# A change to a kernel

A Trainium2 kernel in raw Bass. Each change is traced through the code before it is run; then its result is given, and at the end why.

## The inputs

From the reference program:

~~~python
D_MODEL = 1024
BATCH = 1
SEQ = 256
DEPTH = 2
N_MEM = 256
RMS_EPS = 1e-6
MAX_POS_OFFSET = 1024
MASK_VALUE = -1e30
SSM_GROUPS = 32
SSM_GROUP_CH = 16
SSM_WIDTH = SSM_GROUPS * SSM_GROUP_CH
SSM_STATE = 64
MLA_HEADS = 8
MLA_Q_RANK = 512
MLA_KV_RANK = 256
MLA_NOPE = 64
MLA_ROPE = 32
MLA_V = 64
MLA_WIDTH = MLA_HEADS * MLA_V
ROPE_THETA = 10000.0
Q_BLOCK = 128
HG_HEADS = 4
HG_DK = 128
HG_DV = 128
HG_WIDTH = HG_HEADS * HG_DK
HG_CHUNK = 64
X_HEADS = 4
X_HEAD_DIM = 128
X_WIDTH = X_HEADS * X_HEAD_DIM
D_FF = -(-(8 * D_MODEL) // (3 * 256)) * 256
N_BRANCH = 3
IN_SPLITS = [SSM_WIDTH, MLA_Q_RANK, MLA_KV_RANK, MLA_ROPE,
             HG_HEADS * HG_DK, HG_HEADS * HG_DK, HG_HEADS * HG_DV, HG_HEADS * HG_DV,
             N_BRANCH * D_MODEL]
D_IN = sum(IN_SPLITS)
HEAD_DIM = 64
SWA_Q_HEADS = 8
SWA_KV_HEADS = 2
WINDOW = 128
BLOCK = 128
DIFF_HEADS = 4
DIFF_QK_DIM = 64
DIFF_V_DIM = 2 * DIFF_QK_DIM
D_FF_2 = ((8 * D_MODEL // 3 + 127) // 128) * 128
EPS = 1e-6
def setup_inputs(seed=0):
    out = dict(first_inputs(seed))
    for name, value in second_inputs(seed + 1).items():
        if name != "x":
            out[name + "_2"] = value
    return out
def setup_inputs(seed=0):
    import zlib
    import numpy as np
    out = dict(_drawn_inputs(seed))
    spreads = {}
    factors = {'ssm_lam_re': 8.0,
     'ssm_lam_im': 2.754,
     'ssm_b_re': 3.882,
     'ssm_b_im': 3.739,
     'ssm_c_re': 3.892,
     'ssm_c_im': 3.839,
     'ssm_log_step': 2.934,
     'mla_q_norm': 6.066,
     'norm_cross': 5.526,
     'norm_mem': 2.714,
     'qn_a_2': 8.0,
     'kn_a_2': 8.0,
     'sink_2': 8.0,
     'qn_b_2': 5.236,
     'kn_b_2': 5.571,
     'lk2_2': 3.676,
     'subln_2': 3.592,
     'g_ffn_2': 3.082,
     'conv_b_2': 4.446}
    for name, (base, spread) in spreads.items():
        noise = np.random.default_rng([zlib.crc32(name.encode()), seed]).standard_normal(out[name].shape)
        drawn = base * np.exp(spread * noise) if base else spread * noise
        out[name] = __import__('jax').numpy.asarray(drawn.astype(out[name].dtype))
    for name, factor in factors.items():
        out[name] = (out[name] * factor).astype(out[name].dtype)
    return out
~~~

## The kernel

This version passes the check below. Parts that the changes do not touch are left out, as marked.

~~~python
from contextlib import ExitStack
import numpy as np
import concourse.bass as bass
from concourse import mybir
ALU = mybir.AluOpType
ACT = mybir.ActivationFunctionType
F32 = mybir.dt.float32
F32R = mybir.dt.float32r
I32 = mybir.dt.int32
U8 = mybir.dt.uint8
AX_X = mybir.AxisListType.X
P = 128
S = 256
TT = S // P
DM = 1024
KT = DM // P
DEPTH = 2
# ... lines 18 to 21 left out
PAIRS = 16
# ... lines 23 to 37 left out
HSLOTS = 3
# ... lines 39 to 45 stand in the diff
        X = sb("X", [P, TT, DM])
        XN = sb("XN", [P, TT, DM])
        HTH = sb("HTH", [P, KT, S], F32R)
        HTL = sb("HTL", [P, KT, S], F32R)
        A = sb("A", [P, 6144])
        TB = sb("TB", [P, 8192])
# ... lines 52 to 58 left out
        PB = sb("PB", [P, 2048])
# ... lines 60 to 74 left out
        PAR = sb("PAR", [P, 432])
# ... lines 76 to 85 left out
        SST = sb("SST", [P, 14, 32])
# ... lines 87 to 104 left out
        sem = Sems()
        flat = lambda t: t[:, :, :].rearrange("p a b -> p (a b)")
        aff = A[:, 0:FT * S].rearrange("p (f t) -> p f t", t=S)
        gates = A[:, :].rearrange("p (t n) -> p t n", t=TT)
# ... lines 109 to 128 left out
        memX = TB[:, 2048:4096].rearrange("p (t n) -> p t n", t=TT)
        memSq = TB[:, 4096:6144].rearrange("p (t n) -> p t n", t=TT)
# ... lines 131 to 133 left out
        merged = XN
# ... lines 135 to 157 left out
        C3 = C2 + DEPTH * NR2
        CLS = C3 + 4 * PAIRS
# ... lines 160 to 173 left out
        group = {}
# ... lines 175 to 183 left out
        def ahead(name):
            upto = split_before[name]
            while (upto < len(splits) and upto < split_before[name] + AHEAD
                   and splits[upto][0] < chunk_before[name] + RSLOTS):
                upto += 1
            return upto
        def wait_full(eng, name, split_to=None):
            b, n = group[name]
            if split_to:
                split_to(ahead(name))
# ... lines 194 to 201 stand in the diff
        all_maps = [(tag, l, h) for l in range(DEPTH) for tag, n in (("mla", HEADS), ("cross", XH)) for h in range(n)]
# ... lines 203 to 220 left out
        def _(pe):
            done = {"n": 0}
            open_at = {}
            def begin(*name):
# ... lines 225 to 229 left out
                if use > 1:
                    pe.wait_ge(sem[f"bank_free{b}"], use - 1)
                return banks[b]
            def end(ins, *name):
                split_before[name] = len(splits)
                chunk_before[name] = len(chunks)
                ins.then_inc(sem[f"bank_full{group[name][0]}"], 1)
# ... lines 237 to 272 left out
            def token_out(tag, wname, l, act, K, c0, cols, low="dve", kstep=2):
                ps = [begin(*tag, tt) for tt in range(TT)]
                for k0 in range(0, K, kstep):
                    n, w = chunk(tag, rows(wname, l, k0, kstep, c0, cols), kstep, cols, low)
                    need_rows(act, k0 + kstep)
                    for tt in range(TT):
                        for k in range(kstep):
                            m = product(ps[tt][:, 0:cols], act, w,
                                        lambda a: a[:, k0 + k, tt * P:tt * P + P], lambda b: b[:, k, :],
                                        k0 + k == 0, k0 + k == K - 1)
                        if k0 + kstep == K:
                            end(m, *tag, tt)
                    if k0 + kstep == K:
                        release_with(n, (*tag, TT - 1))
                    else:
                        release(n, m)
# ... lines 289 to 440 left out
            for l in range(DEPTH):
# ... lines 442 to 448 stand in the diff
                    ssm_weights(0)
# ... lines 450 to 479 left out
                token_out(("uq", l, 0), "mla_w_uq", l, qlT, 4, 0, 512, low=None)
                token_out(("uq", l, 1), "mla_w_uq", l, qlT, 4, 512, 256, low=None)
# ... lines 482 to 503 stand in the diff
                freed("lev", l, 8, 0)
                for tt in range(TT):
                    freed("hi", l, tt)
                for tt in range(TT):
                    ps = begin("ho", l, tt)
                    for h in range(HGH):
                        m = pe.matmul(ps[:, h * P:h * P + P], hA[:, tt, h, :], HV[:, tt, h * P:h * P + P],
                                      start=(h == 0), stop=(tt == 0 and h == HGH - 1), skip_group_check=True)
                        if tt == 1:
# ... lines 513 to 524 stand in the diff
                        ps = begin(which, l, j)
# ... lines 526 to 559 left out
# ... lines 560 to 571 stand in the diff
                feature_out(("cq", l), "x_w_q", l, HT, KT, 0, 4)
# ... lines 573 to 576 left out
                for h in range(XH + 3):
                    if h < XH:
                        scores("cross", (l, h), cqT[:, h, :], ckT[:, h, :])
                    if 2 <= h < XH + 2:
                        pe.wait_ge(sem["probs"], probs_at["cross", l, h - 2])
                        probs_T("cross", (l, h - 2))
                    if h >= 3:
# ... lines 584 to 589 left out
                        end(m, "co", l, g)
# ... lines 591 to 597 stand in the diff
                def ffn(tag, wup, wdown, l):
# ... lines 599 to 621 left out
                    for k in range(FT):
# ... lines 623 to 634 left out
# ... lines 635 to 641 stand in the diff
# ... lines 642 to 654 left out
                for j in range(5):
                    token_out(("p2", l, j), "w_in_2", l, HT, KT, 512 * j, 512 if j < 4 else 256, low="pool")
                    if j == 2:
# ... lines 658 to 664 stand in the diff
# ... lines 665 to 685 left out
                    if i >= 3:
# ... lines 687 to 699 left out
                        elif h % 2 == 1:
# ... lines 701 to 703 left out
                            for tt in range(TT):
                                for kt in range(TT):
                                    m = pe.matmul(ps[:, tt * P:tt * P + P], pt[:, kt, tt * P:tt * P + P],
                                                  proj2[:, kt, 1792 + g * P:1792 + g * P + P],
# ... lines 708 to 714 stand in the diff
                for g in range(SWQ // 2):
                    freed("so", l, g)
# ... lines 717 to 728 stand in the diff
        def low_parts(eng, who, done, upto):
            for m in range(done[0], min(upto, len(splits))):
                n, low = splits[m]
# ... lines 732 to 741 left out
        def _(sp):
            sp.dma_start(X[:, :, :], T["x"][0].rearrange("(t p) n -> p t n", p=P)).then_inc(sem["x_rows"], 16)
# ... lines 744 to 779 left out
            for n, (name, srcs, k, cols) in enumerate(chunks):
# ... lines 781 to 790 left out
                dst = W[:, n % RSLOTS, 0:k * cols].rearrange("p (k n) -> p k n", k=k)
# ... lines 792 to 798 stand in the diff
# ... lines 799 to 801 left out
        def _(pool):
# ... lines 803 to 807 left out
            def signal(ins, name, value):
                ins.then_inc(sem[name], 1)
                pool.wait_ge(sem[name], value)
# ... lines 811 to 833 left out
            def tables(l):
                th = SST[:, 6, 16 * l:16 * l + 16]
                wait_full(pool, ("mla", "s", (l - 1, HEADS - 1)))
                wait_full(pool, ("ho", l - 1, 1))
# ... lines 838 to 845 left out
            def split_to(m):
                low_parts(pool, "pool", lows, m)
            def load_mem():
                pool.dma_start(memX, T["mem"][0].rearrange("(t p) n -> p t n", p=P)).then_inc(sem["mem_rows"], 16)
            nrm = 0
            for l in range(DEPTH):
                norm_rstd(nrm, halves=l > 0)
                nrm += 1
                if l == 0:
                    for j in range(ROPE // 2):
                        link(pool.memset(INVF1[:, j:j + 1], float(np.float32(THETA ** (-j / (ROPE // 2)) / (2 * np.pi)))))
# ... lines 857 to 884 stand in the diff
# ... lines 885 to 897 left out
            for l in range(DEPTH):
# ... lines 899 to 916 stand in the diff
# ... lines 917 to 920 left out
            def signal(ins, name, value):
                ins.then_inc(sem[name], 1)
                act.wait_ge(sem[name], value)
            def free_after(ins, *name):
                b, n = group[name]
                ins.then_inc(sem[f"bank_free{b}"], 1)
                act.wait_ge(sem[f"bank_free{b}"], n)
# ... lines 928 to 933 left out
            def split_to(upto):
                for m in range(highs[0], min(upto, len(splits))):
                    n, _ = splits[m]
                    width = chunks[n][2] * chunks[n][3]
                    act.wait_ge(sem[f"w_full{n % RSLOTS}"], raw_full(n))
                    if m >= HSLOTS:
                        s, v = split_release[m - HSLOTS]
                        act.wait_ge(sem[s], v)
                    signal(copy(WH[:, m % HSLOTS, 0:width], W[:, n % RSLOTS, 0:width]), "high", m + 1)
                highs[0] = max(highs[0], upto)
            def full(*name):
                wait_full(act, name, split_to)
            def norm_sums(n, src, squares=XN):
                for tt in range(TT):
                    ins = act.activation(squares[:, tt, :], src[:, tt, :], ACT.Square, accum_out=SSQ[:, n, tt:tt + 1])
                    if tt < TT - 1:
                        link(ins)
                signal(ins, "ssq", n + 1)
# ... lines 952 to 970 left out
            def evict(dst, *name, width=512, func=ACT.Copy, scale=1.0):
                full(*name)
                free_after(act.activation(dst, bank(name)[:, 0:width], func, scale=scale), *name)
# ... lines 974 to 986 left out
            def aff_high(tag, l):
                for k in range(FT):
# ... lines 989 to 992 left out
                    else:
                        act.wait_ge(*down_used(tag, l, k - KT))
# ... lines 995 to 1009 left out
            full("par")
# ... lines 1011 to 1018 stand in the diff
# ... lines 1019 to 1044 left out
            for l in range(DEPTH):
# ... lines 1046 to 1048 left out
                norm_cols(nrm, "norm_mix", l)
# ... lines 1050 to 1056 stand in the diff
                    ssm_weights(0)
                    evict(PAR[:, C2:C3], "par2", width=DEPTH * NR2)
# ... lines 1059 to 1089 left out
                for half in range(2):
                    for tt in range(TT):
# ... lines 1092 to 1097 left out
                        free_after(copy(vt, ps[:, :, NOPE:P], HRSTD[:, 0, 2 + tt:3 + tt]), *name)
# ... lines 1099 to 1105 stand in the diff
                    if i >= 3:
                        full("lev", l, i - 2, 1)
                    dst = hL[i % 2].rearrange("p h (n e m) -> p (h n) e m", e=2, m=m)
                    src = hD.rearrange("p h (n e m) -> p (h n) e m", e=2, m=m)
                    link(act.activation(dst[:, :, 1, :], src[:, :, 1, :], ACT.Exp))
                    signal(act.activation(dst[:, :, 0, :], src[:, :, 0, :], ACT.Exp, scale=-1.0), "level_exp", 8 * l + i)
# ... lines 1112 to 1114 left out
                if l == 1:
                    for tt in range(TT):
                        for h in range(2):
                            full("ffd", l - 1, tt, h)
                gate(0)
# ... lines 1120 to 1132 stand in the diff
                            wait_freed(act, ("y", l, q))
                            signal(act.activation(UT[:, q, :], UT[:, q, :], ACT.Gelu_apprx_tanh), "y_ready", 4 * l + q + 1)
                    gate(n)
# ... lines 1136 to 1157 stand in the diff
                        full(which, l, j)
# ... lines 1159 to 1168 left out
                for h in range(HEADS + 3):
                    if h < HEADS:
                        exps("mla", (l, h), h)
                    if 2 <= h < HEADS + 2:
# ... lines 1173 to 1182 stand in the diff
                nrm += 1
                for j in range(2):
                    evict(two(cqT, j), "cq", l, j)
                for h in range(XH + 3):
                    if h < XH:
                        exps("cross", (l, h), h)
                    if 2 <= h < XH + 2:
# ... lines 1190 to 1196 stand in the diff
                nrm += 1
                for f in range(FT):
                    if (l, f) == (0, 2):
                        ssm_weights(1)
                    full("ff", l, f)
# ... lines 1202 to 1208 stand in the diff
                if l:
# ... lines 1210 to 1218 left out
                for j in range(5):
                    for tt in range(TT):
# ... lines 1221 to 1227 left out
                                   "qk_sq", 2 * (NU * l + j) + tt + 1)
# ... lines 1229 to 1235 stand in the diff
                        evict(two(qkT, t), "qk2", l, t)
# ... lines 1237 to 1242 left out
                    if i >= 3 and i - 3 >= SWQ and i % 2 == 0:
# ... lines 1244 to 1247 left out
                                            accum_out=YSSQ[:, g, 0:1]))
# ... lines 1249 to 1258 stand in the diff
                nrm += 1
# ... lines 1260 to 1262 left out
                for f in range(FT):
# ... lines 1264 to 1267 left out
                    if f >= 1:
# ... lines 1269 to 1275 stand in the diff
            def link(ins):
# ... lines 1277 to 1279 left out
            def signal(ins, name, value):
                ins.then_inc(sem[name], 1)
                dve.wait_ge(sem[name], value)
            def free_after(ins, *name):
                b, n = group[name]
                ins.then_inc(sem[f"bank_free{b}"], 1)
                dve.wait_ge(sem[f"bank_free{b}"], n)
            lows = [0]
            def split_to(upto):
                low_parts(dve, "dve", lows, upto)
            def full(*name):
                wait_full(dve, name, split_to)
# ... lines 1292 to 1373 left out
            def setup_states():
                wait_freed(dve, ("par",))
                lre, lim = PAR[:, C3:C3 + 32], PAR[:, C3 + 32:C3 + 64]
                dve.wait_ge(sem["sst_step"], 1)
# ... lines 1378 to 1501 left out
            for l in range(DEPTH):
# ... lines 1503 to 1509 stand in the diff
                if l == 0:
# ... lines 1511 to 1524 left out
                ssm_states(l, 3)
# ... lines 1526 to 1532 stand in the diff
# ... lines 1533 to 1564 left out
                def level_take(i):
                    for b in range(TT):
                        full("lev", l, i, b)
                        ins = dve.copy_predicated(
                            hA[:, b, :, :], LEVM[:, i, :].rearrange("p (o t) -> p o t", o=1).broadcast_to([P, HGH, P]),
                            bank(("lev", l, i, b))[:, :].rearrange("p (h t) -> p h t", h=HGH))
                        free_after(ins, "lev", l, i, b)
                for i in range(1, 9):
                    level_diff(i)
# ... lines 1574 to 1583 stand in the diff
# ... lines 1584 to 1612 left out
                for tt in range(TT):
                    o = HV[:, tt, :].rearrange("p (h e) -> p h e", h=HGH)
                    r = HRSTD[:, 0, 8 + 4 * tt:12 + 4 * tt].rearrange("p (h o) -> p h o", o=1).broadcast_to([P, HGH, P])
                    full("ho", l, 1)
# ... lines 1617 to 1638 stand in the diff
                def add_branch(tag, n):
                    for tt in range(TT):
                        for h in range(2):
                            name = (tag, l, tt, h)
                            cols = slice(h * 512, h * 512 + 512)
# ... lines 1644 to 1652 left out
                for h in range(HEADS + 1):
                    if h < HEADS:
                        row_max("mla", (l, h), h, QD ** -0.5, MASK[:, :, :])
# ... lines 1656 to 1666 stand in the diff
                for h in range(XH + 3):
                    if h < XH:
                        row_max("cross", (l, h), h, P ** -0.5, None)
                    if 1 <= h < XH + 1:
                        normalize("cross", (l, h - 1), h - 1)
# ... lines 1672 to 1678 stand in the diff
                for f in range(FT):
# ... lines 1680 to 1683 left out
# ... lines 1684 to 1690 stand in the diff
                ins = stt(X[:, tt, :], X[:, tt, :], RSTD[:, nrm, tt:tt + 1], M[:, 0:DM], ALU.mult, ALU.mult)
# ... lines 1692 to 1697 left out
            for l in range(DEPTH):
# ... lines 1699 to 1706 left out
                for u, parts in enumerate(QK_UNITS):
# ... lines 1708 to 1722 left out
                    for c0, n, kind in parts:
# ... lines 1724 to 1736 left out
                        if n == 2:
# ... lines 1738 to 1744 stand in the diff
# ... lines 1745 to 1768 left out
                    if i - 4 >= SWQ and (i - 4) % 2 == 1:
# ... lines 1770 to 1772 left out
                        for tt in range(TT):
                            ins = stt(ybt[:, tt, g * P:g * P + P], ps[:, tt * P:tt * P + P], YSSQ[:, g, tt:tt + 1],
                                      SUBLN[:, l, :], ALU.mult, ALU.mult)
# ... lines 1776 to 1786 stand in the diff
# ... lines 1787 to 1799 left out
# ... lines 1800 to 1806 stand in the diff
# ... lines 1807 to 1816 left out
~~~

## The check

Each version is built for the chip and then run in the instruction-level simulator with its race detector on. The run must end, and the outputs must be finite and agree with the reference within bounds. A version can fail by a data race, a semaphore race, a deadlock, NaN or inf, wrong values, a read of memory that it has not written, or a refusal by the build. The simulator fills memory that was never written with NaN and refuses most reads of bytes that still belong to an earlier tile. The race detector takes semaphore waits and drains, with what follows from them, as order. Queue order serves between TensorE's matmuls and transposes, except in the row-tile case below; on another engine it does not order a compute instruction's write after an earlier compute instruction's read, whatever the distance. It also counts as data races, when nothing orders them, two engines on one PSUM bank and 32-partition quadrant, reads included; two matmuls from different row tiles of one tiling mode into one bank and quadrant; and two Pool instructions in which different Q7 cores both read or both write the same 16 partitions, the cores being counted from each operand's start partition. A wait on an engine's compute instruction covers its earlier compute instructions. Most reads of SBUF or PSUM bytes last written under another tensor's name are refused, padding included.

## Change 1, to the kernel above

~~~diff
--- before.py
+++ after.py
@@ -39,7 +39,7 @@
 WCOLS = 1024
 AHEAD = HSLOTS - 1
 BANKS = 8
-def build(nc, T, out, mark=lambda name: None):
+def build(nc, T, out):
     with ExitStack() as ctx:
         def sb(name, shape, dt=F32):
             return ctx.enter_context(nc.sbuf_tensor(name, shape, dt))
@@ -194,8 +194,6 @@
             eng.wait_ge(sem[f"bank_full{b}"], n)
         def bank(name):
             return banks[group[name][0]]
-        def free(ins, name):
-            ins.then_inc(sem[f"bank_free{group[name][0]}"], 1)
         def wait_freed(eng, name):
             b, n = group[name]
             eng.wait_ge(sem[f"bank_free{b}"], n)
@@ -442,7 +440,6 @@
                 norm_T(nrm)
                 norm_ready(nrm)
                 nrm += 1
-                mark(f"norm{l}")
                 first_low = "dve" if l else "pool"
                 feature_out(("u", l), "w_in", l, HT, KT, 0, 4, low=first_low)
                 if l == 0:
@@ -482,22 +479,20 @@
                 for h in range(2):
                     token_out(("ukv", l, h), "mla_w_ukv", l, kvlT, 2, h * 512, 512, low=None)
                 ssm_out(l, 2)
-                mark(f"ssm{l}")
                 token_out(("gate", l, 0), "w_in", l, HT, KT, 3360, 512, low="pool")
                 ssm_out(l, 3)
                 token_out(("gate", l, 1), "w_in", l, HT, KT, 3360 + 512, 512, low="pool")
                 level(l, 0)
-                level(l, 1)
-                token_out(("gate", l, 2), "w_in", l, HT, KT, 3360 + 1024, 512, low="pool")
-                level(l, 2)
-                level(l, 3)
-                token_out(("gate", l, 3), "w_in", l, HT, KT, 3360 + 1536, 512, low="pool")
-                level(l, 4)
-                level(l, 5)
-                token_out(("gate", l, 4), "w_in", l, HT, KT, 3360 + 2048, 512, low="pool")
-                level(l, 6)
-                level(l, 7)
-                token_out(("gate", l, 5), "w_in", l, HT, KT, 3360 + 2560, 512, low="pool")
+                for n in range(2, 6):
+                    token_out(("gate", l, n), "w_in", l, HT, KT, 3360 + 512 * n, 512, low="pool")
+                    level(l, 2 * n - 3)
+                    if n < 5:
+                        level(l, 2 * n - 2)
+                def glu(h):
+                    token_out(("glu", l, h, 1), "ssm_w_glu", l, HT, 4, DM + h * 512, 512, low="pool")
+                    token_out(("glu", l, h, 0), "ssm_w_glu", l, HT, 4, h * 512, 512, low="pool")
+                pe.wait_ge(sem["y_low"], l + 1)
+                glu(0)
                 level(l, 8)
                 for b in range(TT):
                     freed("lev", l, 7, b)
@@ -513,12 +508,7 @@
                             m = pe.matmul(ps[:, h * P:h * P + P], hA2[:, h, :], HV[:, 0, h * P:h * P + P],
                                           start=False, stop=(h == HGH - 1), skip_group_check=True)
                     end(m, "ho", l, tt)
-                mark(f"ho{l}")
-                pe.wait_ge(sem["y_low"], l + 1)
-                for h in range(2):
-                    token_out(("glu", l, h, 1), "ssm_w_glu", l, HT, 4, DM + h * 512, 512, low="pool")
-                    token_out(("glu", l, h, 0), "ssm_w_glu", l, HT, 4, h * 512, 512, low="pool")
-                mark(f"glu{l}")
+                glu(1)
                 pe.wait_ge(sem["mla_roped"], 2 * (l + 1))
                 for which, tok in (("qT", qtok), ("kT", ktok)):
                     for j in range(HEADS // 2):
@@ -560,12 +550,10 @@
                 for j in range(HEADS // 2):
                     freed("mo", l, j)
                 token_out_wide(("ym", l), "mla_w_o", l, oML, 4, low=None)
-                mark(f"branches{l}")
                 to_T(("mg", l), lambda tt, k: merged[:, tt, k * P:k * P + P], KT, wait=(sem["merged"], 4 * (l + 1)))
                 for j in range(4):
                     freed("mg", l, j)
                 token_out_wide(("wo", l), "w_out", l, HT, KT)
-                mark(f"mix{l}")
                 norm_T(nrm)
                 norm_ready(nrm)
                 nrm += 1
@@ -591,7 +579,6 @@
                 for g in range(XH):
                     freed("co", l, g)
                 token_out_wide(("xo", l), "x_w_o", l, HT, 4, low="pool")
-                mark(f"cross{l}")
                 norm_T(nrm)
                 norm_ready(nrm)
                 nrm += 1
@@ -635,7 +622,6 @@
                         else:
                             release(n, m)
                 ffn("ff", "ffn_w_gate_up", "ffn_w_down", l)
-                mark(f"ffn{l}")
             nrm += 1
             for l in range(DEPTH):
                 norm_T(nrm)
@@ -658,7 +644,6 @@
                         qk_T(0, (0, 1))
                     if j == 3:
                         qk_T(1, (2, 3))
-                mark(f"p2_{l}")
                 maps = [("sw", h) for h in range(SWQ)] + [("df", h) for h in range(2 * DFH)]
                 for i in range(len(maps) + 3):
                     if i == 0:
@@ -708,7 +693,6 @@
                                                   start=(tt == 0 and kt == 0), stop=(tt == 1 and kt == 1),
                                                   skip_group_check=True)
                             end(m, "do", l, g)
-                mark(f"att2_{l}")
                 for g in range(DFH):
                     freed("do", l, g)
                 to_T(("ybT", l), lambda tt, k: ybt[:, tt, k * P:k * P + P], 4)
@@ -717,12 +701,10 @@
                 for j in range(2):
                     freed("ybT", l, j)
                 token_out_wide(("wo2", l), "w_out_2", l, HT, 8, low="pool")
-                mark(f"mix2_{l}")
                 norm_T(nrm)
                 norm_ready(nrm)
                 nrm += 1
                 ffn("f2", "w_up_2", "w_down_2", l)
-                mark(f"ffn2_{l}")
         def down_used(tag, l, k):
             s, v = split_release[down_split[tag, l, k]]
             return sem[s], v
@@ -792,7 +774,6 @@
                 part = cols // len(srcs)
                 for i, src in enumerate(srcs):
                     sp.dma_start(dst[:, :, i * part:(i + 1) * part], src).then_inc(sem[f"w_full{n % RSLOTS}"], 16)
-            mark("end")
             for tt in range(TT):
                 for h in range(2):
                     wait_freed(sp, ("f2d", DEPTH - 1, tt, h))
@@ -857,28 +838,22 @@
                     for j in range(HD // 2):
                         link(pool.memset(INVF2[:, j:j + 1], float(np.float32(THETA ** (-2 * j / HD) / (2 * np.pi)))))
                     signal(pool.memset(SMALL[:, 60:61], 0.0), "inv_freq", 1)
-                mark(f"norm{l}")
-                split_to(ahead(("gate", l, 5, 1)))
+                split_to(ahead(("glu", l, 0, 0, 1)))
                 wait_full(pool, ("ho", l, 1))
                 load_mem()
-                mark(f"ho{l}")
                 split_to(split_before["glu", l, 1, 0, 1])
                 norm_rstd(nrm, halves=False)
                 nrm += 1
                 split_to(split_before["cv", l, 1])
-                mark(f"branches{l}")
-                mark(f"mix{l}")
                 norm_rstd(nrm)
                 nrm += 1
                 if l == 0:
                     signal(pool.memset(flat(HQ), 0.0), "rows_zero", 1)
                 split_to(split_before["xo", l, 1, 1])
-                mark(f"cross{l}")
                 norm_rstd(nrm)
                 nrm += 1
                 if l == 0:
                     tables(1)
-                mark(f"ffn{l}")
             def spread(dst, name, n):
                 pool.dma_start(dst, T[name].rearrange("(o l) n -> o l n", o=1).broadcast_to([P, DEPTH, n]))\
                     .then_inc(sem["gains2"], 16)
@@ -899,18 +874,14 @@
                 norm_rstd(nrm, halves=l > 0)
                 nrm += 1
                 split_to(ahead(("p2", l, 4, 1)))
-                mark(f"p2_{l}")
                 for g in range(DFH):
                     pool.wait_ge(sem["yb_sq"], DFH * l + g + 1)
                     v = YSSQ[:, g, :]
                     link(pool.tensor_scalar(v, v, 1.0 / P, EPS, ALU.mult, ALU.add))
                     signal(pool.tensor_tensor(v, v, NHALF[:, 0:2], ALU.pow), "yb_rstd", DFH * l + g + 1)
-                mark(f"att2_{l}")
                 split_to(split_before["wo2", l, 1, 1])
-                mark(f"mix2_{l}")
                 norm_rstd(nrm)
                 nrm += 1
-                mark(f"ffn2_{l}")
         @block.scalar
         def _(act):
             count = [0]
@@ -1011,8 +982,7 @@
             ps = bank(("par",))
             copy(PAR[:, 0:NR1], ps[:, 0:NR1])
             free_after(copy(PAR[:, C3:CLS + 32], ps[:, C3:CLS + 32]), "par")
-            lre, lim, lst = PAR[:, C3:C3 + 32], PAR[:, C3 + 32:C3 + 64], PAR[:, CLS:CLS + 32]
-            signal(act.activation(SST[:, 0, :], lst, ACT.Exp), "sst_step", 1)
+            signal(act.activation(SST[:, 0, :], PAR[:, CLS:CLS + 32], ACT.Exp), "sst_step", 1)
             def tables(l):
                 act.wait_ge(*((sem["phases"], l) if l else (sem["phases0"], 1)))
                 link(act.activation(cosT, cosT, ACT.Sin, scale=TWO_PI, bias=HALFPI[:, :]))
@@ -1050,7 +1020,6 @@
                 nrm += 1
                 if l == 0:
                     setup_states()
-                mark(f"norm{l}")
                 for j in range(2):
                     evict(two(UT, j), "u", l, j)
                 if l == 0:
@@ -1099,7 +1068,6 @@
                 if l == 0:
                     split_to(ahead(("ukv", l, 1, 1)))
                     setup_rest()
-                mark(f"ssm{l}")
                 def level_exps(i):
                     m = P if i == 8 else LEVELS[i - 1]
                     act.wait_ge(sem["level_diff"], 8 * l + i)
@@ -1120,13 +1088,11 @@
                 act.wait_ge(sem["hk_ready"], l + 1)
                 signal(act.activation(hB, hD, ACT.Ln), "log_f", l + 1)
                 gate(1)
-                level_exps(1)
                 for n in range(2, 6):
                     needed = split_before["gate", l, n, 1]
+                    level_exps(2 * n - 3)
+                    split_to(needed - 1)
                     level_exps(2 * n - 2)
-                    split_to(needed - 1)
-                    if 2 * n - 1 < 8:
-                        level_exps(2 * n - 1)
                     split_to(needed)
                     if n == 4:
                         for q in range(4):
@@ -1136,22 +1102,21 @@
                 for q in range(4):
                     ins = copy(HTH[:, q, :], UT[:, q, :])
                 signal(ins, "y_high", l + 1)
+                def glu_gate(h):
+                    for tt in range(TT):
+                        split_to(ahead(("glu", l, h, 1, tt)))
+                        if 4 * l + 2 * h + tt >= 2:
+                            act.wait_ge(sem["glu_used"], 4 * l + 2 * h + tt - 1)
+                        evict(PB[:, 1024 + 512 * tt:1536 + 512 * tt], "glu", l, h, 1, tt, func=ACT.Sigmoid)
+                glu_gate(0)
                 evict(hA2.rearrange("p a b -> p (a b)"), "lev", l, 8, 0)
                 for tt in range(TT):
                     full("ho", l, tt)
                     ins = act.activation(PB[:, tt * 512:tt * 512 + 512], bank(("ho", l, tt))[:, :], ACT.Square)
                     signal(ins, "ho_sq", 2 * l + tt + 1)
-                mark(f"ho{l}")
-                for h in range(2):
-                    for tt in range(TT):
-                        split_to(ahead(("glu", l, h, 1, tt)))
-                        if 4 * l + 2 * h + tt >= 2:
-                            act.wait_ge(sem["glu_used"], 4 * l + 2 * h + tt - 1)
-                        evict(PB[:, 1024 + 512 * tt:1536 + 512 * tt], "glu", l, h, 1, tt, func=ACT.Sigmoid)
-                    if h == 0:
-                        act.wait_ge(sem["mem_rows"], 16 * (l + 1))
-                        norm_sums(nrm, memX, memSq)
-                mark(f"glu{l}")
+                glu_gate(1)
+                act.wait_ge(sem["mem_rows"], 16 * (l + 1))
+                norm_sums(nrm, memX, memSq)
                 norm_rows(nrm, memX, memX)
                 for which, dst in (("qT", qTm), ("kT", kTm)):
                     for j in range(HEADS // 2):
@@ -1173,10 +1138,8 @@
                         take_PT("mla", (l, h - 2), h - 2)
                     if h >= 4 and h % 2 == 0:
                         evict(oML[:, (h - 4) // 2, :], "mo", l, (h - 4) // 2, width=S)
-                mark(f"branches{l}")
                 for j in range(4):
                     high_of(2 * j, 2, "mg", l, j)
-                mark(f"mix{l}")
                 sums_of(nrm, ("wo", l))
                 norm_rows(nrm, X)
                 norm_cols(nrm, "norm_cross", l)
@@ -1190,7 +1153,6 @@
                         take_PT("cross", (l, h - 2), h - 2)
                     if h >= 3:
                         high_of(h - 3, 1, "co", l, h - 3)
-                mark(f"cross{l}")
                 sums_of(nrm, ("xo", l))
                 norm_rows(nrm, X)
                 norm_cols(nrm, "norm_ffn", l)
@@ -1202,7 +1164,6 @@
                     signal(act.activation(aff[:, f, :], bank(("ff", l, f))[:, 0:S], ACT.Silu),
                            "ffn_gate", FT * l + f + 1)
                 aff_high("ff", l)
-                mark(f"ffn{l}")
             sums_of(nrm, ("ffd", DEPTH - 1))
             nrm += 1
             for l in range(DEPTH):
@@ -1229,7 +1190,6 @@
                         evict(proj2[:, tt, 512 * j:512 * j + width], "p2", l, j, tt, width=width)
                     for t in {2: (0, 1), 3: (2, 3)}.get(j, ()):
                         evict(two(qkT, t), "qk2", l, t)
-                mark(f"p2_{l}")
                 n_maps = SWQ + 2 * DFH
                 for i in range(n_maps + 3):
                     for t in {2: (4, 5), 4: (6,)}.get(i, ()):
@@ -1249,10 +1209,8 @@
                         signal(act.activation(SCR[:, 0:P], ps[:, P:2 * P], ACT.Square,
                                               accum_out=YSSQ[:, g, 1:2]),
                                "yb_sq", DFH * l + g + 1)
-                mark(f"att2_{l}")
                 for j in range(2):
                     high_of(4 + 2 * j, 2, "ybT", l, j)
-                mark(f"mix2_{l}")
                 sums_of(nrm, ("wo2", l))
                 norm_rows(nrm, X)
                 norm_cols(nrm, "g_ffn_2", l)
@@ -1269,7 +1227,6 @@
                         conv_silu(f - 1)
                 conv_silu(FT - 1)
                 aff_high("f2", l)
-                mark(f"ffn2_{l}")
         @block.vector
         def _(dve):
             count = [0]
@@ -1503,7 +1460,6 @@
                 norm_rows(nrm, X)
                 norm_cols(nrm, "norm_mix", l)
                 nrm += 1
-                mark(f"norm{l}")
                 if l == 0:
                     setup_states()
                 split_to(split_before["hq", l, 1])
@@ -1526,7 +1482,6 @@
                 ssm_y(l, 2)
                 if l == 0:
                     setup_last()
-                mark(f"ssm{l}")
                 for j in range(2):
                     wait_freed(dve, ("hf", l, j))
                     wait_freed(dve, ("hq", l, j))
@@ -1574,10 +1529,25 @@
                     if i >= 2:
                         level_take(i - 2)
                     level_mul(i)
-                level_take(7)
                 dve.wait_ge(sem["y_high"], l + 1)
                 part = lambda t: t[:, 0:4, :].rearrange("p a b -> p (a b)")
                 signal(tt_(part(HTL), flat(UT), part(HTH).bitcast(F32), ALU.subtract), "y_low", l + 1)
+                level_take(7)
+                for n in range(6):
+                    for tt in range(TT):
+                        wait_freed(dve, ("gate", l, n, tt))
+                for q in range(4):
+                    full("y", l, q)
+                def glu_out(h):
+                    for tt in range(TT):
+                        cols = slice(h * 512, h * 512 + 512)
+                        wait_freed(dve, ("glu", l, h, 1, tt))
+                        name = ("glu", l, h, 0, tt)
+                        full(*name)
+                        free_after(tt_(merged[:, tt, cols], bank(name)[:, :], PB[:, 1024 + 512 * tt:1536 + 512 * tt], ALU.mult), *name)
+                        signal(tt_(merged[:, tt, cols], merged[:, tt, cols], gates[:, tt, cols], ALU.mult),
+                               "glu_used", 4 * l + 2 * h + tt + 1)
+                glu_out(0)
                 for tt in range(TT):
                     for part in range(2):
                         wait_freed(dve, ("uq", l, part, tt))
@@ -1617,22 +1587,7 @@
                     free_after(tt_(o, bank(("ho", l, tt))[:, :].rearrange("p (h e) -> p h e", h=HGH), r, ALU.mult),
                                "ho", l, tt)
                     signal(tt_(HV[:, tt, :], HV[:, tt, :], HG[:, tt, :], ALU.mult), "ho_ready", 2 * l + tt + 1)
-                mark(f"ho{l}")
-                for n in range(6):
-                    for tt in range(TT):
-                        wait_freed(dve, ("gate", l, n, tt))
-                for q in range(4):
-                    full("y", l, q)
-                for h in range(2):
-                    for tt in range(TT):
-                        cols = slice(h * 512, h * 512 + 512)
-                        wait_freed(dve, ("glu", l, h, 1, tt))
-                        name = ("glu", l, h, 0, tt)
-                        full(*name)
-                        free_after(tt_(merged[:, tt, cols], bank(name)[:, :], PB[:, 1024 + 512 * tt:1536 + 512 * tt], ALU.mult), *name)
-                        signal(tt_(merged[:, tt, cols], merged[:, tt, cols], gates[:, tt, cols], ALU.mult),
-                               "glu_used", 4 * l + 2 * h + tt + 1)
-                mark(f"glu{l}")
+                glu_out(1)
                 norm_rows(nrm, memX, memX)
                 norm_cols(nrm, "norm_mem", l)
                 nrm += 1
@@ -1656,11 +1611,9 @@
                     if h >= 1:
                         normalize("mla", (l, h - 1), h - 1)
                 add_branch("ym", 1)
-                mark(f"branches{l}")
                 for j in range(4):
                     low_of(2 * j, 2, "mg", l, j)
                 add_x("wo", l)
-                mark(f"mix{l}")
                 norm_rows(nrm, X)
                 norm_cols(nrm, "norm_cross", l)
                 nrm += 1
@@ -1672,7 +1625,6 @@
                     if h >= 3:
                         low_of(h - 3, 1, "co", l, h - 3)
                 add_x("xo", l)
-                mark(f"cross{l}")
                 norm_rows(nrm, X)
                 norm_cols(nrm, "norm_ffn", l)
                 nrm += 1
@@ -1684,7 +1636,6 @@
                     free_after(tt_(aff[:, f, :], aff[:, f, :], bank(("ff", l, f))[:, S:2 * S], ALU.mult), "ff", l, f)
                 aff_low("ff", l)
                 add_x("ffd", l)
-                mark(f"ffn{l}")
             dve.wait_ge(sem["rstd"], nrm + 1)
             dve.wait_ge(sem["final_gain"], 16)
             for tt in range(TT):
@@ -1738,7 +1689,6 @@
                             for c in range(2):
                                 link(dve.tensor_copy(kdup[:, :, :, c * HD:c * HD + HD], v))
                     signal(ins, "roped2", NU * l + u + 1)
-                mark(f"p2_{l}")
                 n_maps = SWQ + 2 * DFH
                 for i in range(n_maps + 4):
                     if i < n_maps:
@@ -1776,11 +1726,9 @@
                             if tt == 0:
                                 link(ins)
                         free_after(ins, "do", l, g)
-                mark(f"att2_{l}")
                 for j in range(2):
                     low_of(4 + 2 * j, 2, "ybT", l, j)
                 add_x("wo2", l)
-                mark(f"mix2_{l}")
                 norm_rows(nrm, X)
                 norm_cols(nrm, "g_ffn_2", l)
                 nrm += 1
@@ -1800,7 +1748,6 @@
                 up_mul(FT - 1)
                 aff_low("f2", l)
                 add_x("f2d", l)
-                mark(f"ffn2_{l}")
 def kernel(**inputs):
     import concourse.bacc as bacc
     from concourse.bass_utils import run_bass_kernel_spmd
~~~

### Trace

1. Hunks in order.
- `build` loses `mark`, every visible `mark(...)` call goes, and the helper `free` goes.
- PE: levels and gates are reordered. `level(l, 1)` moves after gate 2, and each later gate carries `2n-3` and `2n-2`. `glu(0)` and the wait on `y_low` move before `level(l, 8)`; `glu(1)` follows "ho".
- Pool: the first split target becomes `ahead(("glu", l, 0, 0, 1))`.
- ACT: `lre` and `lim` are dropped. `level_exps(2n-3)`, `split_to(needed - 1)`, `level_exps(2n-2)` run per gate. `glu_gate(0)` precedes the `lev 8` eviction; `glu_gate(1)` and then `norm_sums(nrm, memX, memSq)` follow "ho".
- DVE: `y_low` moves before `level_take(7)`. The waits on gates and `y`, and `glu_out(0)`, move before the MLA part; `glu_out(1)` comes after "ho". Memory touched by `glu_out`: `merged` (= `XN`), `PB[:, 1024:2048]`, `gates`, banks, `glu_used`.

2. Does a removed name leave a user? `mark` had a no-op default and all printed calls are removed. `lst` is inlined as `PAR[:, CLS:CLS + 32]`, the same slice. DVE's `setup_states` defines its own `lre, lim`. The call of `build` in `kernel` and the other omitted lines cannot be inspected. Nothing printed still uses a removed name.

3. Is every level still issued and exponentiated once? PE: 0; n=2: 1, 2; n=3: 3, 4; n=4: 5, 6; n=5: 7; then 8. ACT: n=2: 1, 2; n=3: 3, 4; n=4: 5, 6; n=5: 7, 8. The signal value `8 * l + i` stays monotone. The counts agree.

4. Can ACT and PE wait on each other over the levels? For `i >= 3`, `level_exps(i)` waits for `lev i-2`.
- n=3: exps 3 needs lev 1, which PE issues after gate 2. ACT has already split gate 2 and run `gate(2)`. Exps 4 needs lev 2, issued next, whose exponent is from n=2.
- n=4: exps 5 and 6 need lev 3 and 4, after gate 3, which ACT has evicted.
- n=5: exps 7 and 8 need lev 5 and 6, after gate 4, which `gate(4)` evicted.

Every needed exponent is two levels old, so no cycle appears here.

5. The weight slots: `HSLOTS = 3`, and split m waits for the release of m-3. A gate has KT/kstep = 4 splits g..g+3, so `needed` = g+4. `split_to(needed - 1)` ends with g+2, which waits for g-1, the last split of the previous gate, already complete. `split_to(needed)` takes g+3, which waits for g. That needs PE to reach gate n, after level `2n-4`, whose exponent ACT made in trip n-1 (for n=2 this is level 0, which has no exponent). `full("lev", ...)` also calls `split_to(ahead(...))`, at most g+2 exclusive for the next gate, whose releases are in the previous gate. This closes.

6. The banks: the body of `begin` is omitted; taking the eight banks as a rotation gives this sequence from gate 0: gate0 0-1, y3 2, gate1 3-4, lev0 5-6, gate2 7-8, lev1 9-10, lev2 11-12, gate3 13-14, lev3 15-16, lev4 17-18, gate4 19-20, lev5 21-22, lev6 23-24, gate5 25-26, lev7 27-28, glu(0,1) 29-30, glu(0,0) 31-32, lev8 33, ho 34-35, glu(1,1) 36-37, glu(1,0) 38-39.

Gate3 needs lev0 freed: `level_take(0)` at DVE i=2, before `level_mul(2)`. Gate4 needs lev2 freed: take 2 at i=4. Gate5 needs lev4: take 4 at i=6, which waits on nothing past exps 5. The glu(0) pairs need lev5 and lev6: takes at i=7 and i=8. The second ho needs lev7, taken before `glu_out(0)`. The last glu group needs glu(0,0) tt0, freed in `glu_out(0)`. No cycle under that rotation.

7. Does the early `y_low` wait on PE hang? DVE signals it after `level_mul(8)` and `y_high`. ACT signals `y_high` after exps 8 and `gate(5)`. PE has issued gate5 and lev7 before waiting. `level_take(7)` now follows `y_low`, and PE does not need that take until `freed("lev", l, 7, b)`, after `glu(0)`. Overwriting `HTH[:, 0:4]` and `HTL[:, 0:4]` is safe against the gate matmuls, since `y_high` follows the gate 5 full wait and `y_low` follows `y_high`.

8. The glu splits s..s+7, two per `token_out` (K=4, kstep 2). Splits s and s+1 are made ahead at gate 5. `glu_gate(0)` calls `split_to` up to s+4; split s+3 waits for release s, which is in glu(0,1) itself. The lev 8 eviction takes s+4 and s+5, waiting for s+1 and s+2. Pool's new target is at most s+6, so its low parts need exactly those highs, and these do not depend on "ho" or on `load_mem`. Pool then waits for `ho 1`, so no loop closes. `glu_gate(1)` gives s+6 and s+7 before ACT waits for `mem_rows`, so Pool's next split is served.

9. `glu_used`: at l=0, h=1, tt=0 the ACT wait is for 1, at tt=1 for 2, both from `glu_out(0)`, which does not depend on ho. At l=1, h=0, tt=0 the wait is for 3, from layer 0's `glu_out(1)`. In `glu_out`, `wait_freed(dve, ("glu", l, h, 1, tt))` orders the sigmoid write before the DVE read, and `free_after` orders the first product before the in-place one.

10. Does the early sigmoid write to `PB[:, 1024:2048]` meet a reader? Before the write ACT waits for glu(0,1). PE was then past lev7 and past `y_low`, hence DVE past `level_mul(8)`. TensorE completes matmuls in program order, as the Trainium skill's TensorE page states, so lev7 is complete. Only lev8, hA2 and take 7 remain of the levels. Where `hL` and the other operands lie is in omitted lines. If two 1024-wide `hL` buffers filled PB, level 8 would use parity 0 and columns 1024 up would be parity 1, last read by lev7; that is only a possibility. The ho squares use `PB[:, 0:1024]`, disjoint from the sigmoids.

11. Does the MLA part on DVE conflict? In the old order ACT could already evict glu 0 into PB with no wait on that part (PE waited for `mla_roped` only after glu), so PB 1024 up cannot be its scratch in a passing race check. For `merged` the same argument is not available: DVE used to write it after the MLA lines and now writes columns 0 to 512 before them. A scratch in `XN`, or level operands there, would break it; the lines deciding this are left out. No printed access of that phase uses `XN`: ACT's memory squares name `memSq`, and the squares for ho name `PB`.

12. Moving `norm_sums` on `memX` after `glu_gate(1)` only delays it. Its data wait `mem_rows` goes with it, and `norm_rows` still follows. No consumer of its sums sits between. `level_take(7)` after `y_low` still precedes ho, because PE waits for both lev7 frees.

13. Weighing: counts, splits, banks and the semaphore chains close on the printed lines. The riskiest new access is the early write of `merged[:, tt, cols]`, preceded by `full(*name)` on glu(0,0); the rest of its safety depends on unseen aliases of `XN`. With no failure reached, the forecast is a pass.

Verdict before the run: it passes the check (chance of passing: 70 in 100).

### Result

The version passed the check.

## Why change 1 passed

A near version deadlocked:

~~~text
DeadlockException: Deadlock detected!
simulate(): machine quiescent with 43 timeline(s) still parked — deadlock:
  core 0 I-11640: parked on SemWait { wait: SyncWait { sync_type: semaphore, id: 110, ant_name: Some("low_pool"), wait_mode: sem_ge_imm, wait_value: Some(55), wait_reg: None }, receive_overhead_ns: 0 }
  core 0 I-13036: parked on SemWait { wait: SyncWait { sync_type: semaphore, id: 121, ant_name: Some("bank_full7"), wait_mode: sem_ge_imm, wait_value: Some(11), wait_reg: None }, receive_overhead_ns: 8 }
[cut]
~~~

From that version to this one (the hunks that bear on the fault; 34 others are left out):

~~~diff
--- before.py
+++ after.py
@@ -854,15 +839,11 @@
                         link(pool.memset(INVF2[:, j:j + 1], float(np.float32(THETA ** (-2 * j / HD) / (2 * np.pi)))))
                     signal(pool.memset(SMALL[:, 60:61], 0.0), "inv_freq", 1)
-                mark(f"norm{l}")
-                split_to(ahead(("gate", l, 5, 1)))
+                split_to(ahead(("glu", l, 0, 0, 1)))
                 wait_full(pool, ("ho", l, 1))
                 load_mem()
-                mark(f"ho{l}")
                 split_to(split_before["glu", l, 1, 0, 1])
                 norm_rstd(nrm, halves=False)
                 nrm += 1
                 split_to(split_before["cv", l, 1])
-                mark(f"branches{l}")
-                mark(f"mix{l}")
                 norm_rstd(nrm)
                 nrm += 1
~~~

The easiest break was between Pool and TensorE. `glu(0)` now stands before the "ho" matmuls, and its weights are built with `low="pool"`. With K=4 and `kstep=2`, each `token_out` makes two splits, so `glu(0)` needs four: s to s+3, where s is the first after gate 5.

Pool makes low parts only up to its target, then stops at `wait_full(pool, ("ho", l, 1))`. The near version kept `split_to(ahead(("gate", l, 5, 1)))`. As `AHEAD` is 2, that covers at most s and s+1. TensorE then needs the low part of s+2, which Pool makes only after "ho", which TensorE issues only after `glu(0)`.

The message fits: one wait on `low_pool` for 55 (likely TensorE's), one on `bank_full7` for 11 (likely Pool's wait for "ho"). It names no engines.

The passing line is `split_to(ahead(("glu", l, 0, 0, 1)))`. `ahead` starts at `split_before`, here s+4 as an exclusive bound, so all four low parts come before Pool waits. It may add s+4 and s+5; their high parts wait for releases of s+1 and s+2, both inside `glu(0)`. The rule, that a wait must not stand ahead of work its producer needs, follows from the code. The kernel before the change could keep the gate target because "ho" came before every glu.

On a chip. No chip run of this version is shown, and a pass in the simulator leaves that open.

The trace in hindsight. The forecast was right. Step 8 decided it, on the right queue pair, but showed only the upper side: "Pool's new target is at most s+6". It did not state the lower bound that matters, at least s+4 against the four splits of `glu(0)`, nor that the gate target would stop at s+2.

Step 1 is false in "each later gate carries `2n-3` and `2n-2`": `if n < 5` leaves gate 5 with level 7 alone, as step 3 counts.

Step 6 rested on a guessed bank rotation and on the unseen `ssm_out` and `level`. Steps 10 and 11 rested on left-out aliases of `PB` and `XN`. The pass settles, for the simulator's check, that the early writes to `PB` and `merged` race with nothing.

To carry over. When matmuls move ahead of the event a helper engine waits for, count the operands they need and check that the helper's target before that wait covers all of them, not only its usual look-ahead.
